# A change to a kernel

A Trainium2 kernel in raw Bass. Each change is traced through the code before it is run; then its result is given, and at the end why.

## The inputs

From the reference program:

~~~python
D_MODEL = 1024
BATCH = 1
SEQ = 2048
DEPTH = 1
CHUNK = 64
ROPE_THETA = 10000.0
A_HEADS = 8
A_KV_HEADS = 2
A_HEAD_DIM = 64
A_WINDOW = 128
A_WINDOW_CHUNKS = A_WINDOW // CHUNK
B_HEADS = 4
B_HEAD_DIM = 64
B_V_DIM = 2 * B_HEAD_DIM
Q_BLOCK = 128
N_GROUPS = 4
EXPERTS_PER_GROUP = 8
N_EXPERTS = N_GROUPS * EXPERTS_PER_GROUP
TOP_K = 2
EXPERT_FF = 512
ALPHA = (2.0 * DEPTH) ** 0.25
BETA = (8.0 * DEPTH) ** -0.25
LN_EPS = 1e-5
RMS_EPS = 1e-5
NEG_INF = -1e30
A_Q_W = A_HEADS * A_HEAD_DIM
A_KV_W = A_KV_HEADS * A_HEAD_DIM
B_QK_W = B_HEADS * 2 * B_HEAD_DIM
B_V_W = B_HEADS * B_V_DIM
GATE_W = 2 * D_MODEL
IN_SIZES = [A_Q_W, A_KV_W, A_KV_W, B_QK_W, B_QK_W, B_V_W, GATE_W]
IN_W = sum(IN_SIZES)
IN_SPLITS = [int(v) for v in np.cumsum(IN_SIZES[:-1])]
kernel_name = 'hybrid_swa_sink_diffattn_hmoe_deepnorm'
_drawn_inputs = setup_inputs
def setup_inputs(seed: int = 0) -> dict:
    key = jax.random.key(seed)
    ks = jax.random.split(key, 24)
    L, D = DEPTH, D_MODEL
    f32 = jnp.float32
    nrm = lambda k, shape, std: (jax.random.normal(k, shape, f32) * std)
    x = jax.random.normal(ks[0], (BATCH, SEQ, D), f32)
    offs = jax.random.randint(ks[1], (BATCH, 1), 0, 1024, dtype=jnp.int32)
    positions = (jnp.arange(SEQ, dtype=jnp.int32)[None, :] + offs).astype(jnp.int32)
    return {
        'x': x,
        'positions': positions,
        'w_in': nrm(ks[2], (L, D, IN_W), D ** -0.5),
        'b_gate': nrm(ks[3], (L, GATE_W), 0.02),
        'sinks': nrm(ks[4], (L, A_HEADS), 0.5),
        'lambda_q1': nrm(ks[5], (L, B_HEAD_DIM), 0.1),
        'lambda_k1': nrm(ks[6], (L, B_HEAD_DIM), 0.1),
        'lambda_q2': nrm(ks[7], (L, B_HEAD_DIM), 0.1),
        'lambda_k2': nrm(ks[8], (L, B_HEAD_DIM), 0.1),
        'subln_g': 1.0 + nrm(ks[9], (L, B_V_DIM), 0.02),
        'w_proj_a': nrm(ks[10], (L, A_Q_W, D), BETA * A_Q_W ** -0.5),
        'w_proj_b': nrm(ks[11], (L, B_V_W, D), BETA * B_V_W ** -0.5),
        'w_out': nrm(ks[12], (L, D, D), BETA * D ** -0.5),
        'ln1_g': 1.0 + nrm(ks[13], (L, D), 0.02),
        'ln1_b': nrm(ks[14], (L, D), 0.02),
        'w_group': nrm(ks[15], (L, D, N_GROUPS), D ** -0.5),
        'b_group': nrm(ks[16], (L, N_GROUPS), 0.01),
        'w_router': nrm(ks[17], (L, D, N_EXPERTS), D ** -0.5),
        'b_router': nrm(ks[18], (L, N_EXPERTS), 0.01),
        'w_gate_up': nrm(ks[19], (L, N_EXPERTS, D, 2 * EXPERT_FF), D ** -0.5),
        'w_down': nrm(ks[20], (L, N_EXPERTS, EXPERT_FF, D), BETA * EXPERT_FF ** -0.5),
        'ln2_g': 1.0 + nrm(ks[21], (L, D), 0.02),
        'ln2_b': nrm(ks[22], (L, D), 0.02),
    }
def setup_inputs(seed=0):
    import zlib
    import numpy as np
    out = dict(_drawn_inputs(seed))
    spreads = {}
    factors = {'b_gate': 8.0,
     'sinks': 200.0,
     'lambda_q1': 176.275,
     'lambda_k1': 3.495,
     'lambda_q2': 4.37,
     'lambda_k2': 5.533,
     'subln_g': 20.618,
     'b_group': 22.554,
     'b_router': 15.597,
     'ln2_g': 20.683,
     'ln2_b': 21.381,
     'w_proj_a': 4.61}
    for name, (base, spread) in spreads.items():
        noise = np.random.default_rng([zlib.crc32(name.encode()), seed]).standard_normal(out[name].shape)
        drawn = base * np.exp(spread * noise) if base else spread * noise
        out[name] = __import__('jax').numpy.asarray(drawn.astype(out[name].dtype))
    for name, factor in factors.items():
        out[name] = (out[name] * factor).astype(out[name].dtype)
    return out
~~~

## The kernel

This version passes the check below. Parts that the changes do not touch are left out, as marked.

~~~python
import math
from contextlib import ExitStack
import numpy as np
import concourse.bass as bass
from concourse import mybir
from concourse.alu_op_type import AluOpType as ALU
F32 = mybir.dt.float32
F32R = mybir.dt.float32r
I32 = mybir.dt.int32
ACT = mybir.ActivationFunctionType
AX = mybir.AxisListType
P = 128
SEQ = 2048
D = 1024
KD = D // P
NT = SEQ // P
# ... lines 17 to 23 left out
NG = 4
EPG = 8
NE = NG * EPG
FF = 512
ALPHA = 2.0 ** 0.25
EPS = 1e-5
NEG = -1e30
SCALE = HD ** -0.5
# ... lines 32 to 36 left out
QKV = A_Q + 2 * A_K + 2 * B_QK + B_V
GATE = 2 * D
BANK = 512
# ... lines 40 to 43 left out
MAXT = (2 * SEQ) // P + NE - 1
class Phase:
    def __init__(self, nc, name):
        self.nc, self.name, self.ctx, self.used = nc, name, ExitStack(), []
# ... lines 48 to 56 left out
    def sb(self, name, shape, dt=F32):
        return self.ctx.enter_context(self.nc.sbuf_tensor(f"{self.name}_{name}", shape, dt))
    def ps(self, name, shape, dt=F32):
        return self.ctx.enter_context(self.nc.psum_tensor(f"{self.name}_{name}", shape, dt))
    def sem(self, name):
        self.used.append(self.nc.alloc_semaphore(f"{self.name}_{name}"))
        return self.used[-1]
    def sems(self, name, n):
        return [self.sem(f"{name}{i}") for i in range(n)]
    def block(self):
        return self.ctx.enter_context(self.nc.Block())
def settled(eng, passed):
    eng.sem_inc(passed, 1)
# ... lines 70 to 73 left out
        zeroed, made = ph.sem("zeroed"), ph.sem("made")
# ... lines 75 to 82 left out
def prepare_phase(nc, w_in, positions, inv_freq, w_hi, w_lo, cos_t, sin_t, nsin_t):
    NB = 4
    POOL_LOW = (1, 4, 6)
# ... lines 86 to 91 left out
        raw = ph.sb("raw", [P, NB, QKV])
# ... lines 93 to 133 left out
            def link(ins):
                steps[0] += 1
                ins.then_inc(table_step, 1)
                dve.wait_ge(table_step, steps[0])
# ... lines 138 to 164 left out
def project_phase(nc, x, w_hi, w_lo, cos_t, sin_t, nsin_t, ident, xt_hi, xt_lo, qk_hi, qk_lo, v_hi, v_lo):
    HX = D // 2
    with Phase(nc, "j") as ph:
# ... lines 168 to 177 left out
        pg = [ph.ps(f"pg{j}", [P, BANK]) for j in range(5)]
        pt = [ph.ps(f"pt{j}", [P, BANK]) for j in range(2)]
        px = ph.ps("px", [P, HX])
# ... lines 181 to 184 left out
        scaled, rotated = ph.sem("scaled"), ph.sem("rotated")
        transposed, qk_hi_done, qk_lo_done = ph.sem("transposed"), ph.sem("qk_hi_done"), ph.sem("qk_lo_done")
        stored = ph.sem("stored")
# ... lines 188 to 192 left out
            def load(t, u):
                sp.dma_start(x_in[:, u, :], x[0, bass.ts(t, P), :]).then_inc(x_loaded[u], 16)
            def store(t, u):
                sp.wait_ge(x_lo, 2 * t + 3)
                sp.dma_start(xt_hi[bass.ds(t, 1)], f(xh[:, u, :])).then_inc(x_stored[u], 16)
                sp.dma_start(xt_lo[bass.ds(t, 1)], f(xl[:, u, :])).then_inc(x_stored[u], 16)
# ... lines 199 to 320 left out
        def _(dve):
# ... lines 322 to 329 left out
            def tile(t, i, u, last):
# ... lines 331 to 333 left out
                def rotate(r):
# ... lines 335 to 348 left out
                    last = nc.vector.tensor_tensor(out[:, :, 1, :], src[:, :, 0, :],
# ... lines 350 to 380 left out
        raw = ph.sb("raw", [P, 2, GATE])
        w_hi = ph.sb("w_hi", [P, KD, GATE], F32R)
        w_lo = ph.sb("w_lo", [P, KD, GATE], F32R)
        xh = ph.sb("xh", [P, 2, D], F32R)
        xl = ph.sb("xl", [P, 2, D], F32R)
        bias = ph.sb("bias", [P, GATE])
        out = ph.sb("out", [P, GATE])
        pg = [ph.ps(f"pg{j}", [P, BANK]) for j in range(8)]
        w_loaded, w_his, w_los = ph.sems("w_loaded", 2), ph.sem("w_his"), ph.sem("w_los")
        x_loaded, b_loaded = ph.sems("x_loaded", 2), ph.sem("b_loaded")
        product, biased, gated, stored = ph.sem("product"), ph.sem("biased"), ph.sem("gated"), ph.sem("stored")
# ... lines 392 to 395 left out
            def load(t, u):
                sp.dma_start(f(xh[:, u, :]), xt_hi[bass.ds(t, 1)]).then_inc(x_loaded[u], 16)
                sp.dma_start(f(xl[:, u, :]), xt_lo[bass.ds(t, 1)]).then_inc(x_loaded[u], 16)
# ... lines 399 to 493 left out
        raw = ph.sb("raw", [P, 2, D])
# ... lines 495 to 502 left out
        scores, maxed, summed, exped = ph.sem("scores"), ph.sem("maxed"), ph.sem("summed"), ph.sem("exped")
        turned, t_hi, t_lo, pv, scaled = (ph.sem(n) for n in ("turned", "t_hi", "t_lo", "pv", "scaled"))
        added, stored = ph.sem("added"), ph.sems("stored", 2)
# ... lines 506 to 533 left out
            def store(t, u):
                sp.wait_ge(added, 2 * t + 2)
                sp.dma_start(oa[bass.ts(t, P), :], o[:, u].rearrange("p g h d -> p (g h d)")).then_inc(stored[u], 16)
            def step(s, u):
                sp.wait_ge(scores, 2 * s + 2)
                load_qk(s + 2, u)
                sp.wait_ge(pv, 2 * s)
                load_v(s + 1, 1 - u)
                store(s - 1, 1 - u)
# ... lines 543 to 705 left out
def diff_attention_phase(nc, lambdas, ident, qk_hi, qk_lo, v_hi, v_lo, ob):
# ... lines 707 to 711 left out
    before = [sum(groups[:i]) for i in range(NQ + 1)]
# ... lines 713 to 727 left out
    with Phase(nc, "b") as ph:
# ... lines 729 to 757 left out
        pv, scaled, added, stored = ph.sem("pv"), ph.sem("scaled"), ph.sem("added"), ph.sems("stored", 2)
        lam_loaded, lam_step, lam_ready, mask_step = ph.sem("lam_loaded"), ph.sem("lam_step"), ph.sem("lam_ready"), ph.sem("mask_step")
        maxed, inverted, coefed = ph.sem("maxed"), ph.sem("inverted"), ph.sem("coefed")
# ... lines 761 to 887 left out
        def _(dve):
# ... lines 889 to 917 left out
            def invert(h, i):
                u, k = i % (AHEAD + 1), NQ * h + i
                dve.wait_ge(exped, MAPS * (k + 1))
                if i > AHEAD:
                    dve.wait_ge(scaled, k + 2 - AHEAD)
                nc.vector.reciprocal(inv[:, u, :], sums[:, u, :]).then_inc(inverted, 1)
# ... lines 924 to 939 left out
            with dve.Fori(0, B_HEADS) as h:
# ... lines 941 to 949 left out
                for n, (i, g) in enumerate(steps):
# ... lines 951 to 962 left out
# ... lines 963 to 969 stand in the diff
        xin = ph.sb("xin", [P, 2, D])
# ... lines 971 to 976 left out
        gam = ph.sb("gam", [P, D])
        bet = ph.sb("bet", [P, D])
        sg = ph.sb("sg", [P, BV])
        eps = ph.sb("eps", [P, 1])
        ss, rt, ri = (ph.sb(n, [P, B_HEADS]) for n in ("ss", "rt", "ri"))
        st = ph.sb("st", [P, 2, 6])
        mv = ph.sb("mv", [P, 2])
        sd, rs = ph.sb("sd", [P, 1]), ph.sb("rs", [P, 1])
        pt = ph.ps("pt", [P, D])
        psa, psb, psw = ph.ps("psa", [P, D]), ph.ps("psb", [P, D]), ph.ps("psw", [P, D])
        passed = ph.sem("passed")
        vec_in, vec_step = ph.sem("vec_in"), ph.sem("vec_step")
        oin_in, gt_in, xin_in = ph.sems("oin_in", 2), ph.sems("gt_in", 2), ph.sems("xin_in", 2)
        squared, rooted, normed, rms_step, norm_step = (ph.sem(n) for n in ("squared", "rooted", "normed", "rms_step", "norm_step"))
# ... lines 991 to 994 left out
        var_done, sd_done, centred, affine = (ph.sem(n) for n in ("var_done", "sd_done", "centred", "affine"))
        out_step, stored = ph.sem("out_step"), ph.sems("stored", 2)
# ... lines 997 to 999 left out
        def over_steps(eng, step):
            step(0, 0, 0)
            step(1, 0, 1)
            with eng.Fori(1, NT // 2 - 1) as i:
                for u in range(2):
                    step(2 * i + u, i, u)
            for t in range(NT - 2, NT + 2):
                step(t, t // 2, t % 2)
# ... lines 1008 to 1019 left out
            def step(t, k, u):
                if is_tile(t + 2):
                    sp.wait_ge(ab_turned, t + 1)
                    load_o(t + 2, u)
                if is_tile(t - 1) and is_tile(t + 1):
                    sp.wait_ge(gated_b, t)
                    load_g(t + 1, 1 - u)
                if is_tile(t - 2) and is_tile(t):
                    sp.wait_ge(y_done, t - 1)
                    load_x(t, u)
# ... lines 1030 to 1035 left out
        def _(pe):
# ... lines 1037 to 1072 left out
            over_steps(pe, step)
        @block.scalar
# ... lines 1075 to 1081 stand in the diff
            def high_ab(t):
                act.wait_ge(ab_turned, t + 1)
                nc.scalar.activation(abh[:], pt[:], ACT.Copy).then_inc(ab_hi, 1)
            def step(t, k, u):
                if is_tile(t - 1):
                    act.wait_ge(m_turned, t)
                    nc.scalar.activation(mh[:], pt[:], ACT.Copy).then_inc(m_hi, 1)
                if is_tile(t + 1):
                    root(t + 1)
                if is_tile(t - 2):
                    act.wait_ge(var_done, t - 1)
                    nc.scalar.activation(sd[:], mv[:, 1:2], ACT.Sqrt, bias=eps[:]).then_inc(sd_done, 1)
                if is_tile(t + 1):
                    high_ab(t + 1)
# ... lines 1096 to 1106 stand in the diff
            pool.wait_ge(vec_in, 48)
            def step(t, k, u):
                if is_tile(t - 2):
                    pool.wait_ge(centred, t - 1)
                    nc.gpsimd.tensor_tensor(y[:, u, :], y[:, u, :], gam[:], ALU.mult).then_inc(out_step, 1)
                    pool.wait_ge(out_step, t - 1)
                    nc.gpsimd.tensor_tensor(y[:, u, :], y[:, u, :], bet[:], ALU.add).then_inc(affine, 1)
                if is_tile(t):
                    pool.wait_ge(gated_b, t + 1)
                    nc.gpsimd.tensor_tensor(pa[:], pa[:], pb[:], ALU.add).then_inc(mixed, 1)
            over_steps(pool, step)
        @block.vector
        def _(dve):
# ... lines 1120 to 1138 left out
                nc.vector.tensor_tensor(abl[:], pt[:], f(abh[:]), ALU.subtract).then_inc(ab_lo, 1)
# ... lines 1140 to 1146 stand in the diff
                nc.vector.bn_stats(st[:, 1, :], y[:, u, BANK:]).then_inc(norm_step, 1)
# ... lines 1148 to 1154 left out
            def step(t, k, u):
                if is_tile(t - 1):
                    dve.wait_ge(m_hi, t)
                    nc.vector.tensor_tensor(ml[:], pt[:], f(mh[:]), ALU.subtract).then_inc(m_lo, 1)
                if is_tile(t + 1):
                    rms(t + 1, k + u, 1 - u)
                if is_tile(t - 2):
                    norm(t - 2, k - 1, u)
                if is_tile(t):
                    dve.wait_ge(a_done, t + 1)
                    dve.wait_ge(gt_in[u], 16 * (k + 1))
                    nc.vector.tensor_tensor(pa[:], psa[:], gt[:, u, 0:D], ALU.mult).then_inc(gated_a, 1)
                    dve.wait_ge(b_done, t + 1)
                    nc.vector.tensor_tensor(pb[:], psb[:], gt[:, u, D:], ALU.mult).then_inc(gated_b, 1)
                if is_tile(t + 1):
                    low_ab(t + 1)
# ... lines 1171 to 1177 stand in the diff
    with Phase(nc, "r") as ph:
        xin = ph.sb("xin", [P, B, D])
# ... lines 1180 to 1186 left out
        br = ph.sb("br", [P, NL])
# ... lines 1188 to 1195 stand in the diff
        o1, o2, both, wide = (ph.sb(n, [P, NT, NG, EPG]) for n in ("o1", "o2", "both", "wide"))
        before = ph.sb("before", [P, NT + 1, NE])
        place = ph.sb("place", [P, NT, NE])
        cnt, cnt_f, tiles, first, ones32 = ph.sb("cnt", [P, NE], I32), *(ph.sb(n, [P, NE]) for n in ("cnt_f", "tiles", "first", "ones32"))
        incl = ph.sb("incl", [P, NE])
        base = ph.sb("base", [P, NE])
# ... lines 1202 to 1206 left out
        pc = ph.ps("pc", [P, NE])
        lt_done, folded, fold_step = ph.sem("lt_done"), ph.sem("folded"), ph.sem("fold_step")
# ... lines 1209 to 1215 stand in the diff
            with nc.allow_non_contiguous_dma("short rows of the router's weights"):
                sp.dma_start(wr[:, :, 0:NG], w_group[0].rearrange("(k p) n -> p k n", p=P)).then_inc(w_loaded, 16)
# ... lines 1218 to 1225 stand in the diff
                    sp.dma_start(xin[:, u, :], x1[bass.ts(B * i + u, P), :]).then_inc(loaded[u], 16)
            for n in range(raw.shape[1]):
# ... lines 1228 to 1230 left out
        def _(pool):
# ... lines 1232 to 1234 left out
            nc.gpsimd.affine_select(out=tri[:], in_=tri[:], compare_op=ALU.is_ge, fill=0.0, base=-1,
                                    pattern=[[1, P]], channel_multiplier=-1).then_inc(consts, 1)
            nc.gpsimd.iota(desc_i[:], [[-1, EPG]], base=EPG, channel_multiplier=0).then_inc(consts, 1)
# ... lines 1238 to 1254 stand in the diff
            pe.sem_inc(turned, B)
# ... lines 1256 to 1295 left out
        def _(act):
# ... lines 1297 to 1313 left out
            nc.scalar.activation(e2[:], e2[:], ACT.Exp).then_inc(exp_out, 1)
        @block.vector
# ... lines 1316 to 1321 stand in the diff
                dve.wait_ge(folded, i + 1)
                nc.vector.tensor_tensor(lg[:, B * i:B * (i + 1), :], pl[:], br[:].unsqueeze(1).to_broadcast([P, B, NL]), ALU.add).then_inc(logits, 1)
# ... lines 1324 to 1334 left out
            step = [0]
            def link(ins):
                step[0] += 1
                ins.then_inc(chain, 1)
                dve.wait_ge(chain, step[0])
# ... lines 1340 to 1348 stand in the diff
                link(tt(key[:], key[:], desc[:, 0:n].unsqueeze(1).to_broadcast([P, NT, n]), ALU.mult))
                link(red(km[:], key[:], axis=AX.X, op=ALU.max))
# ... lines 1351 to 1368 left out
            ins.then_inc(counted, 1)
# ... lines 1370 to 1379 stand in the diff
            link(ts(cnt[:], cnt[:], 7, None, ALU.arith_shift_right))
            link(nc.vector.tensor_copy(tiles[:], cnt[:]))
# ... lines 1382 to 1387 left out
            link(tt(place[:], pp[:], base[:].unsqueeze(1).to_broadcast([P, NT, NE]), ALU.add))
            for c, o in enumerate((o1, o2)):
# ... lines 1390 to 1396 stand in the diff
    KF = FF // P
    NS = KD + KF
    PIECES = 2
    HP = FF // PIECES
    HX = D // 2
    with Phase(nc, "e") as ph:
# ... lines 1403 to 1408 left out
        h = ph.sb("h", [P, FF])
# ... lines 1410 to 1419 stand in the diff
        passed = ph.sem("passed")
        tab_in, tab_turned, tab_done = ph.sem("tab_in"), ph.sem("tab_turned"), ph.sem("tab_done")
        raw_in = ph.sems("raw_in", NS)
        w_hi, w_lo, w_lo_pool = ph.sem("w_hi"), ph.sem("w_lo"), ph.sem("w_lo_pool")
# ... lines 1424 to 1438 stand in the diff
        def wait_low(eng, e, s):
# ... lines 1440 to 1443 left out
        def low(eng, e, s, done):
            eng.wait_ge(w_hi, NS * e + s + 1)
            (nc.gpsimd if done is w_lo_pool else nc.vector).tensor_tensor(
                wl[:, slot(e, s), :], raw[:, s:s + 1, :], f(wh[:, slot(e, s), :]), ALU.subtract).then_inc(done, 1)
        def piece(p):
# ... lines 1449 to 1480 stand in the diff
                with pool.If(b0 + 1 < b1):
# ... lines 1482 to 1502 stand in the diff
                    at = half * HX + c
# ... lines 1504 to 1539 left out
            with pe.Fori(0, NE) as e:
                b0, b1 = tiles(pe, e)
                with pe.Fori(b0, b1) as g:
# ... lines 1543 to 1550 left out
                    turn_x(g + 1, 1)
# ... lines 1552 to 1558 stand in the diff
                        act.wait_ge(raw_in[s], 16 * e)
                    if s >= EARLY:
                        if s < KD:
                            act.wait_ge(up_done, PIECES * b0 + 1)
                        else:
                            act.wait_ge(down_done, b0 + 1)
                    nc.scalar.activation(wh[:, slot(e, s), :], raw[:, s:s + 1, :], ACT.Copy).then_inc(w_hi, 1)
# ... lines 1566 to 1574 stand in the diff
# ... lines 1575 to 1582 left out
            def expert(e, last):
                b0, b1 = tiles(act, e)
                tile(b0, None if last else e + 1)
                with act.If(b0 + 1 < b1):
# ... lines 1587 to 1593 stand in the diff
            high(0, 0, range(NS))
            with act.Fori(0, NE - 1) as e:
                b1 = expert(e, False)
                high(e + 1, b1, range(EARLY, LATE_X))
# ... lines 1598 to 1614 stand in the diff
# ... lines 1615 to 1633 left out
            def expert(e, last):
                b0, b1 = tiles(dve, e)
                tile(b0, None if last else e + 1)
                with dve.If(b0 + 1 < b1):
                    with dve.Fori(b0 + 1, b1) as g:
                        low_x(g, 1)
                        result(g - 1)
                        tile(g)
# ... lines 1642 to 1649 stand in the diff
            for s in VECTOR_LOW:
                low(dve, 0, s, w_lo)
            with dve.Fori(0, NE - 1) as e:
                b1 = expert(e, False)
                for s in range(EARLY, NS):
# ... lines 1655 to 1658 left out
                    low(dve, e + 1, s, w_lo)
# ... lines 1660 to 1788 stand in the diff
    xt_hi, xt_lo = dram("xt_hi", (NT, P, D)), dram("xt_lo", (NT, P, D))
    qk_hi, qk_lo = dram("qk_hi", (NPIECE, P, SEQ)), dram("qk_lo", (NPIECE, P, SEQ))
    v_hi, v_lo = dram("v_hi", (NT, P, VW)), dram("v_lo", (NT, P, VW))
    gates = dram("gates", (SEQ, GATE))
    with ExitStack() as ctx:
        ident = ctx.enter_context(nc.sbuf_tensor("ident", [P, P], F32))
        constants_phase(nc, ident, None)
        with Phase(nc, "qkv") as ph:
            w_hi = ph.sb("w_hi", [P, KD, QKV], F32R)
            w_lo = ph.sb("w_lo", [P, KD, QKV], F32R)
# ... lines 1799 to 1801 left out
        gates_phase(nc, a["w_in"], a["b_gate"], xt_hi, xt_lo, gates)
# ... lines 1803 to 1829 stand in the diff
_INS = ["x", "positions", "w_in", "b_gate", "sinks", "lambda_q1", "lambda_k1", "lambda_q2", "lambda_k2", "subln_g",
# ... lines 1831 to 1844 left out
~~~

## The check

Each version is built for the chip and then run in the instruction-level simulator with its race detector on. The run must end, and the outputs must be finite and agree with the reference within bounds. A version can fail by a data race, a semaphore race, a deadlock, NaN or inf, wrong values, a read of memory that it has not written, or a refusal by the build. The simulator fills memory that was never written with NaN and refuses most reads of bytes that still belong to an earlier tile.

## Change 1, to the kernel above

~~~diff
--- before.py
+++ after.py
@@ -963,7 +963,7 @@
                     for made in scores_at[n]:
                         copies(h, *made)
                     copied_blocks = [j for j, c in scores_at[n] if c == groups[j] - 1]
-def merge_phase(nc, ident, w_hi, w_lo, oa, ob, gates, x, subln_g, ln_g, ln_b, x1):
+def merge_phase(nc, ident, w_hi, w_lo, oa, ob, gates, x, subln_g, ln_g, ln_b, x1, acc):
     KA, KB = A_Q // P, B_V // P
     with Phase(nc, "m") as ph:
         gt = ph.sb("gt", [P, 2, GATE])
@@ -1075,7 +1075,7 @@
         def _(act):
             act.wait_ge(vec_step, 2)
             for u in range(2):
-                act.sem_inc(stored[u], 16)
+                act.sem_inc(stored[u], 32)
             def root(t):
                 act.wait_ge(squared, t + 1)
                 nc.scalar.activation(rt[:], ss[:], ACT.Sqrt, bias=eps[:], scale=1.0 / BV).then_inc(rooted, 1)
@@ -1096,11 +1096,12 @@
                 if is_tile(t - 2):
                     act.wait_ge(affine, t - 1)
                     act.dma_start(x1[bass.ts(t - 2, P), :], y[:, u, :]).then_inc(stored[u], 16)
+                    act.dma_start(acc[bass.ts(t - 2, P), :], y[:, u, :]).then_inc(stored[u], 16)
             root(0)
             high_ab(0)
             over_steps(act, step)
             for u in range(2):
-                act.wait_ge(stored[u], 16 * (NT // 2 + 1))
+                act.wait_ge(stored[u], 32 * (NT // 2 + 1))
         @block.gpsimd
         def _(pool):
             nc.gpsimd.memset(eps[:], EPS).then_inc(vec_step, 1)
@@ -1140,7 +1141,7 @@
             def norm(t, k, u):
                 dve.wait_ge(w_done, t + 1)
                 dve.wait_ge(xin_in[u], 16 * (k + 1))
-                dve.wait_ge(stored[u], 16 * (k + 1))
+                dve.wait_ge(stored[u], 32 * (k + 1))
                 nc.vector.scalar_tensor_tensor(y[:, u, :], xin[:, u, :], ALPHA, psw[:], ALU.mult, ALU.add).then_inc(y_done, 1)
                 dve.wait_ge(y_done, t + 1)
                 nc.vector.bn_stats(st[:, 0, :], y[:, u, 0:BANK])
@@ -1171,7 +1172,7 @@
             rms(0, 0, 0)
             low_ab(0)
             over_steps(dve, step)
-def route_phase(nc, ident, x1, w_group, b_group, w_router, b_router, slots, wts, bounds, slot_token, raw, load_raw):
+def route_phase(nc, ident, x1, w_group, b_group, w_router, b_router, bounds, slot_pair, x1_pad, raw, load_raw):
     NL = NG + NE
     B = BANK // P
     NBATCH = NT // B
@@ -1188,8 +1189,10 @@
         lg = ph.sb("lg", [P, NT, NL])
         tri, ones = ph.sb("tri", [P, P]), ph.sb("ones", [P, P])
         desc_i, desc = ph.sb("desc_i", [P, EPG], I32), ph.sb("desc", [P, EPG])
-        tok_i, tok = ph.sb("tok_i", [P, NT], I32), ph.sb("tok", [P, NT])
-        zero = ph.sb("zero", [MAXT + 1, P])
+        tok_i, pair = ph.sb("tok_i", [P, NT], I32), ph.sb("pair", [P, NT, 2, 2])
+        spare_i, spare = ph.sb("spare_i", [MAXT + 1, P], I32), ph.sb("spare", [MAXT + 1, P, 2])
+        zero = ph.sb("zero", [P, D])
+        slots = ph.sb("slots", [P, 2, NT], I32)
         gm, km, z, pg, m1, m2, e2, rr = (ph.sb(n, [P, NT, 1]) for n in ("gm", "km", "z", "pg", "m1", "m2", "e2", "rr"))
         gk, gsel, gexp = (ph.sb(n, [P, NT, NG]) for n in ("gk", "gsel", "gexp"))
         el, ek, sel1, sel2, el2 = (ph.sb(n, [P, NT, EPG]) for n in ("el", "ek", "sel1", "sel2", "el2"))
@@ -1209,7 +1212,7 @@
         loaded, w_loaded, consts, split = ph.sems("loaded", B), ph.sem("w_loaded"), ph.sem("consts"), ph.sem("split")
         turned, t_hi, t_lo, product, logits = (ph.sem(n) for n in ("turned", "t_hi", "t_lo", "product", "logits"))
         chain, exp_in, exp_out, counted, zeroed, scattered = (ph.sem(n) for n in ("chain", "exp_in", "exp_out", "counted", "zeroed", "scattered"))
-        placed, raw_in = ph.sem("placed"), ph.sem("raw_in")
+        placed, raw_in, spared = ph.sem("placed"), ph.sem("raw_in"), ph.sem("spared")
         block = ph.block()
         @block.sync
         def _(sp):
@@ -1218,8 +1221,10 @@
                 sp.dma_start(wr[:, :, NG:], w_router[0].rearrange("(k p) n -> p k n", p=P)).then_inc(w_loaded, 16)
             sp.dma_start(br[:, 0:NG], b_group.to_broadcast([P, NG])).then_inc(w_loaded, 16)
             sp.dma_start(br[:, NG:], b_router.to_broadcast([P, NE])).then_inc(w_loaded, 16)
-            sp.wait_ge(consts, 7)
-            sp.dma_start(slot_token.rearrange("(t p) n -> t (p n)", p=P), zero[:]).then_inc(zeroed, 16)
+            sp.wait_ge(consts, 8)
+            sp.dma_start(x1_pad, zero[:]).then_inc(zeroed, 16)
+            sp.wait_ge(spared, 2)
+            sp.dma_start(slot_pair.rearrange("(t p) n -> t (p n)", p=P), spare[:].rearrange("t p n -> t (p n)")).then_inc(zeroed, 16)
             with sp.Fori(0, NBATCH) as i:
                 for u in range(B):
                     sp.wait_ge(turned, B * i + u + 1)
@@ -1238,17 +1243,18 @@
             nc.gpsimd.iota(tok_i[:], [[P, NT]], base=0, channel_multiplier=1).then_inc(consts, 1)
             nc.gpsimd.memset(ones32[:], 1.0).then_inc(consts, 1)
             nc.gpsimd.memset(zero[:], 0.0).then_inc(consts, 1)
+            nc.gpsimd.iota(spare_i[:], [[1, P]], base=SEQ, channel_multiplier=0).then_inc(consts, 1)
             nc.gpsimd.memset(fold[:], 0.0).then_inc(fold_step, 1)
             for part in range(2):
                 pool.wait_ge(fold_step, part + 1)
                 nc.gpsimd.affine_select(out=fold[:], in_=fold[:], compare_op=ALU.not_equal, fill=1.0, base=-part * NL,
                                         pattern=[[-1, NL]], channel_multiplier=1).then_inc(fold_step, 1)
-            pool.wait_ge(zeroed, 16)
+            pool.wait_ge(zeroed, 32)
             pool.wait_ge(placed, 1)
             for t in range(NT):
                 for c in range(2):
-                    pool.indirect_dma_start(out=slot_token, out_offset=bass.IndirectOffsetOnAxis(ap=slots[:, c, t:t + 1], axis=0),
-                                            in_=tok[:, t:t + 1], in_offset=None).then_inc(scattered, 16)
+                    pool.indirect_dma_start(out=slot_pair, out_offset=bass.IndirectOffsetOnAxis(ap=slots[:, c, t:t + 1], axis=0),
+                                            in_=pair[:, t, c, :], in_offset=None).then_inc(scattered, 16)
             pool.wait_ge(scattered, 16 * 2 * NT)
         @block.tensor
         def _(pe):
@@ -1316,6 +1322,9 @@
         def _(dve):
             dve.sem_inc(t_lo, 2)
             dve.sem_inc(logits, 1)
+            dve.wait_ge(consts, 8)
+            nc.vector.memset(spare[:, :, 1], 0.0).then_inc(spared, 1)
+            nc.vector.tensor_copy(spare[:, :, 0], spare_i[:]).then_inc(spared, 1)
             dve.wait_ge(split, 1)
             nc.vector.tensor_tensor(wr_lo, wr[:], f(wr_hi), ALU.subtract).then_inc(split, 1)
             def read(i):
@@ -1340,9 +1349,9 @@
             def over(ap, n):
                 return ap.to_broadcast([P, NT, n])
             tt, ts, red = nc.vector.tensor_tensor, nc.vector.tensor_scalar, nc.vector.tensor_reduce
-            dve.wait_ge(consts, 7)
             link(nc.vector.tensor_copy(desc[:], desc_i[:]))
-            link(nc.vector.tensor_copy(tok[:], tok_i[:]))
+            link(nc.vector.tensor_copy(pair[:, :, 0, 0], tok_i[:]))
+            link(nc.vector.tensor_copy(pair[:, :, 1, 0], tok_i[:]))
             def first_of_best(vals, best, key, sel, n):
                 link(red(best[:], vals, axis=AX.X, op=ALU.max))
                 link(tt(key[:], vals, over(best[:], n), ALU.is_equal))
@@ -1370,10 +1379,10 @@
             dve.wait_ge(exp_out, 2)
             link(red(z[:], gexp[:], axis=AX.X, op=ALU.add))
             link(nc.vector.reciprocal(pg[:], z[:]))
-            link(ts(rr[:], e2[:], 1.0, None, ALU.add))
+            link(ts(rr[:], e2[:], 1.0, ALPHA, ALU.add, ALU.mult))
             link(nc.vector.reciprocal(rr[:], rr[:]))
-            link(tt(wts[:, 0, :].unsqueeze(2), pg[:], rr[:], ALU.mult))
-            link(tt(wts[:, 1, :].unsqueeze(2), wts[:, 0, :].unsqueeze(2), e2[:], ALU.mult))
+            link(tt(pair[:, :, 0, 1:2], pg[:], rr[:], ALU.mult))
+            link(tt(pair[:, :, 1, 1:2], pair[:, :, 0, 1:2], e2[:], ALU.mult))
             dve.wait_ge(product, NBATCH + 1)
             link(ts(cnt_f[:], pc[:], float(P - 1), None, ALU.add))
             link(nc.vector.tensor_copy(cnt[:], cnt_f[:]))
@@ -1390,7 +1399,7 @@
                 link(tt(wide[:].rearrange("p t g e -> p t (g e)"), o[:].rearrange("p t g e -> p t (g e)"), place[:], ALU.mult))
                 link(red(slot_f[:, c, :].unsqueeze(2), wide[:].rearrange("p t g e -> p t (g e)"), axis=AX.X, op=ALU.add))
             nc.vector.tensor_copy(slots[:], slot_f[:]).then_inc(placed, 1)
-def expert_phase(nc, ident, x1, slot_token, bounds, raw, load_raw, ys):
+def expert_phase(nc, ident, x1, slot_pair, bounds, raw, load_raw, acc):
     EARLY = 4
     LATE_X = 6
     POOL_LOW = (1, 2, 3)
@@ -1410,10 +1419,11 @@
         hh = ph.sb("hh", [P, FF], F32R)
         hl = ph.sb("hl", [P, FF], F32R)
         yo = ph.sb("yo", [P, D])
-        zero = ph.sb("zero", [P, D])
-        tab = ph.sb("tab", [MAXT + 1, P])
+        tab = ph.sb("tab", [MAXT + 1, P, 2])
         idx = ph.sb("idx", [P, MAXT + 1], I32)
-        idx1 = ph.sb("idx1", [P, 1], I32)
+        weight = ph.sb("weight", [P, MAXT + 1])
+        idx_in = ph.sb("idx_in", [P, 1], I32)
+        idx_out = ph.sb("idx_out", [P, 1], I32)
         p_gate, p_up = ph.ps("p_gate", [P, FF]), [ph.ps(f"p_up{p}", [P, BANK]) for p in range(PIECES)]
         py, px = ph.ps("py", [P, D]), ph.ps("px", [P, HX])
         phh = [ph.ps(f"phh{p}", [P, BANK]) for p in range(PIECES)]
@@ -1424,15 +1434,13 @@
         picked, gathered, x_turned, x_hi, x_lo = (ph.sem(n) for n in ("picked", "gathered", "x_turned", "x_hi", "x_lo"))
         gate_done, up_done, silu_done, h_done, h_turned, h_hi, h_lo = (
             ph.sem(n) for n in ("gate_done", "up_done", "silu_done", "h_done", "h_turned", "h_hi", "h_lo"))
-        down_done, y_out, stored = ph.sem("down_done"), ph.sem("y_out"), ph.sem("stored")
-        zeroed, rest = ph.sem("zeroed"), ph.sem("rest")
+        down_done, y_out, added, picked_out = ph.sem("down_done"), ph.sem("y_out"), ph.sem("added"), ph.sem("picked_out")
+        zeroed = ph.sem("zeroed")
         block = ph.block()
-        def tiles(eng, e):
-            b0 = eng.value_load(bounds[0:1, bass.ds(e, 1)], min_val=0, max_val=MAXT - 1)
+        def tiles(eng, e, least=0):
+            b0 = eng.value_load(bounds[0:1, bass.ds(e, 1)], min_val=least, max_val=MAXT - 1)
             b1 = eng.value_load(bounds[0:1, bass.ds(e + 1, 1)], min_val=1, max_val=MAXT)
             return b0, b1
-        def all_tiles(eng):
-            return eng.value_load(bounds[0:1, NE:NE + 1], min_val=NE, max_val=MAXT)
         def slot(e, s):
             return bass.ds(s + (EARLY * (e % 2) if s < EARLY else EARLY), 1)
         VECTOR_LOW = [s for s in range(NS) if s not in POOL_LOW]
@@ -1449,32 +1457,38 @@
             return slice(p * HP, (p + 1) * HP)
         @block.sync
         def _(sp):
-            sp.dma_start(tab[:], slot_token.rearrange("(t p) n -> t (p n)", p=P)).then_inc(tab_in, 16)
-            sp.wait_ge(zeroed, 1)
-            n = all_tiles(sp)
-            with sp.Fori(0, n) as _g:
-                sp.sem_inc(rest, 16)
-            with sp.Fori(n, MAXT + 1) as g:
-                sp.dma_start(ys[bass.ts(g, P), :], zero[:]).then_inc(rest, 16)
+            sp.dma_start(tab[:].rearrange("t p n -> t (p n)"), slot_pair.rearrange("(t p) n -> t (p n)", p=P)).then_inc(tab_in, 16)
             with sp.Fori(0, NE - 1) as e:
                 for s in range(NS):
                     wait_low(sp, e, s)
                     load_raw(sp, raw, e + 1, s).then_inc(raw_in[s], 16)
-            sp.wait_ge(rest, (MAXT + 1) * 16)
         @block.gpsimd
         def _(pool):
-            nc.gpsimd.memset(zero[:], 0.0).then_inc(zeroed, 1)
+            nc.gpsimd.memset(yo[:], 0.0).then_inc(zeroed, 1)
+            pool.wait_ge(zeroed, 1)
+            settled(pool, passed)
+            pool.dma_start(acc[SEQ:, :], yo[:]).then_inc(added, 16)
             def gather(g):
                 settled(pool, passed)
-                nc.gpsimd.tensor_copy(idx1[:], idx[:, bass.ds(g, 1)]).then_inc(picked, 1)
+                nc.gpsimd.tensor_copy(idx_in[:], idx[:, bass.ds(g, 1)]).then_inc(picked, 1)
                 pool.wait_ge(picked, g + 1)
                 settled(pool, passed)
                 pool.indirect_dma_start(out=xg[:], out_offset=None, in_=x1,
-                                        in_offset=bass.IndirectOffsetOnAxis(ap=idx1[:, 0:1], axis=0)).then_inc(gathered, 16)
-            def expert(e, last):
-                b0, b1 = tiles(pool, e)
+                                        in_offset=bass.IndirectOffsetOnAxis(ap=idx_in[:, 0:1], axis=0)).then_inc(gathered, 16)
+            def add_rows(g):
+                settled(pool, passed)
+                nc.gpsimd.tensor_copy(idx_out[:], idx[:, bass.ds(g, 1)]).then_inc(picked_out, 1)
+                pool.wait_ge(picked_out, g + 1)
+                pool.wait_ge(y_out, g + 2)
+                settled(pool, passed)
+                pool.indirect_dma_start(out=acc, out_offset=bass.IndirectOffsetOnAxis(ap=idx_out[:, 0:1], axis=0),
+                                        in_=yo[:], in_offset=None, compute_op=ALU.add).then_inc(added, 16)
+            def expert(e, first, last):
+                b0, b1 = (0, tiles(pool, e)[1]) if first else tiles(pool, e, least=1)
                 pool.wait_ge(x_turned, 2 * b0 + 2)
                 gather(b0 + 1)
+                if not first:
+                    add_rows(b0 - 1)
                 if not last:
                     for s in POOL_LOW:
                         low(pool, e + 1, s, w_lo_pool)
@@ -1482,21 +1496,28 @@
                     with pool.Fori(b0 + 1, b1) as g:
                         pool.wait_ge(x_turned, 2 * g + 2)
                         gather(g + 1)
+                        add_rows(g - 1)
                 return b1
-            pool.wait_ge(tab_done, 1)
+            pool.wait_ge(tab_done, 2)
             gather(0)
             for s in POOL_LOW:
                 low(pool, 0, s, w_lo_pool)
-            with pool.Fori(0, NE - 1) as e:
-                expert(e, False)
-            b1 = expert(NE - 1, True)
+            expert(0, True, False)
+            with pool.Fori(1, NE - 1) as e:
+                expert(e, False, False)
+            b1 = expert(NE - 1, False, True)
+            add_rows(b1 - 1)
             pool.wait_ge(gathered, 16 * (b1 + 1))
+            pool.wait_ge(added, 16 * (b1 + 1))
+            settled(pool, passed)
         @block.tensor
         def _(pe):
             pe.sem_inc(up_done, 1)
             pe.sem_inc(down_done, 1)
             pe.wait_ge(tab_in, 16)
-            nc.tensor.transpose(px[:, 0:MAXT + 1], tab[:], ident[0:MAXT + 1, 0:MAXT + 1]).then_inc(tab_turned, 1)
+            for n in range(2):
+                last = nc.tensor.transpose(px[:, n * (MAXT + 1):(n + 1) * (MAXT + 1)], tab[:, :, n], ident[0:MAXT + 1, 0:MAXT + 1])
+            last.then_inc(tab_turned, 1)
             def turn_x(g, half):
                 pe.wait_ge(x_lo, 2 * g + half + 1)
                 for c in range(0, HX, P):
@@ -1552,7 +1573,6 @@
                     down(g, e, 1).then_inc(down_done, 1)
         @block.scalar
         def _(act):
-            act.sem_inc(stored, 16)
             def high(e, b0, slices):
                 for s in slices:
                     if not (isinstance(e, int) and e == 0):
@@ -1566,9 +1586,6 @@
             def high_x(g, half):
                 act.wait_ge(x_turned, 2 * g + half + 1)
                 nc.scalar.activation(xh[:, half * HX:(half + 1) * HX], px[:], ACT.Copy).then_inc(x_hi, 1)
-            def store(g):
-                act.wait_ge(y_out, g + 2)
-                act.dma_start(ys[bass.ts(g, P), :], yo[:]).then_inc(stored, 16)
             def tile(g, early_of=None):
                 act.wait_ge(gate_done, g + 1)
                 nc.scalar.activation(act_g[:], p_gate[:], ACT.Silu).then_inc(silu_done, 1)
@@ -1587,7 +1604,6 @@
                     with act.Fori(b0 + 1, b1) as g:
                         high_x(g, 1)
                         tile(g)
-                        store(g - 1)
                 return b1
             high_x(0, 0)
             high_x(0, 1)
@@ -1598,17 +1614,14 @@
                 high_x(b1, 1)
                 high(e + 1, b1, range(LATE_X, KD))
                 high(e + 1, b1, range(KD, NS))
-                store(b1 - 1)
             b1 = expert(NE - 1, True)
             high_x(b1, 1)
-            store(b1 - 1)
-            act.wait_ge(stored, 16 * (b1 + 1))
-            settled(act, passed)
         @block.vector
         def _(dve):
             dve.wait_ge(tab_turned, 1)
             nc.vector.tensor_copy(idx[:], px[:, 0:MAXT + 1]).then_inc(tab_done, 1)
-            dve.wait_ge(tab_done, 1)
+            nc.vector.tensor_copy(weight[:], px[:, MAXT + 1:2 * (MAXT + 1)]).then_inc(tab_done, 1)
+            dve.wait_ge(tab_done, 2)
             dve.sem_inc(x_lo, 1)
             def low_x(g, half):
                 dve.wait_ge(x_hi, 2 * g + half + 1)
@@ -1642,8 +1655,8 @@
                 return b1
             def result(g):
                 dve.wait_ge(down_done, g + 2)
-                dve.wait_ge(stored, 16 * (g + 1))
-                nc.vector.tensor_scalar(yo[:], py[:], 1.0, None, ALU.mult).then_inc(y_out, 1)
+                dve.wait_ge(added, 16 * (g + 1))
+                nc.vector.tensor_scalar(yo[:], py[:], weight[:, bass.ds(g, 1)], None, ALU.mult).then_inc(y_out, 1)
             dve.sem_inc(y_out, 1)
             low_x(0, 0)
             low_x(0, 1)
@@ -1660,129 +1673,93 @@
             b1 = expert(NE - 1, True)
             low_x(b1, 1)
             result(b1 - 1)
-def combine_phase(nc, x1, ys, slots, wts, ln_g, ln_b, out):
+def final_phase(nc, acc, ln_g, ln_b, out):
     NB = 4
     with Phase(nc, "o") as ph:
-        xin, y1, y2, z = (ph.sb(n, [P, NB, D]) for n in ("xin", "y1", "y2", "z"))
-        sl = ph.sb("sl", [P, NB, 2, 1], I32)
-        ww = ph.sb("ww", [P, NB, 2, 1])
+        z = ph.sb("z", [P, NB, D])
         gam, bet = ph.sb("gam", [P, D]), ph.sb("bet", [P, D])
         st, mv = ph.sb("st", [P, NB, 2, 6]), ph.sb("mv", [P, NB, 2])
         sd, rs, shift = (ph.sb(n, [P, NB]) for n in ("sd", "rs", "shift"))
         eps = ph.sb("eps", [P, 1])
         passed = ph.sem("passed")
         vec_in, eps_set, loaded = ph.sem("vec_in"), ph.sem("eps_set"), ph.sems("loaded", NB)
-        picked, got = ph.sem("picked"), ph.sems("got", NB)
-        scaled, weighed, first_in, summed, counted = (ph.sem(n) for n in ("scaled", "weighed", "first_in", "summed", "counted"))
-        var_done, sd_done, inverted, shifted, normed, times, finished = (
-            ph.sem(n) for n in ("var_done", "sd_done", "inverted", "shifted", "normed", "times", "finished"))
+        counted, var_done, sd_done, inverted, shifted, normed, times, finished = (
+            ph.sem(n) for n in ("counted", "var_done", "sd_done", "inverted", "shifted", "normed", "times", "finished"))
         stored = ph.sems("stored", NB)
         block = ph.block()
-        def over_steps(eng, step):
-            def static(t):
-                step(t, lambda j: ((t - j) % NB, (t - j) // NB) if 0 <= t - j < NT else None)
-            for t in range(NB):
-                static(t)
-            with eng.Fori(1, NT // NB) as i:
-                for v in range(NB):
-                    step(NB * i + v, lambda j, v=v: ((v - j) % NB, i + (v - j) // NB))
-            for t in range(NT, NT + NB + 1):
-                static(t)
         @block.sync
         def _(sp):
+            def load(t):
+                sp.dma_start(z[:, t % NB, :], acc[t * P:(t + 1) * P, :]).then_inc(loaded[t % NB], 16)
+            def store(t):
+                sp.wait_ge(finished, t + 1)
+                sp.dma_start(out[0, t * P:(t + 1) * P, :], z[:, t % NB, :]).then_inc(stored[t % NB], 16)
+            for t in range(NB):
+                load(t)
             for src, dst in ((ln_g, gam), (ln_b, bet)):
                 sp.dma_start(dst[:], src.to_broadcast([P, D])).then_inc(vec_in, 16)
+            for t in range(NT):
+                store(t)
+                if t >= 1 and t + NB - 1 < NT:
+                    sp.wait_ge(stored[(t - 1) % NB], 16 * ((t - 1) // NB + 1))
+                    load(t + NB - 1)
             for b in range(NB):
-                sp.sem_inc(stored[b], 16)
-            def step(t, of):
-                if of(0):
-                    b, k = of(0)
-                    if of(NB):
-                        sp.wait_ge(scaled, t - NB + 1)
-                    sp.dma_start(xin[:, b, :], x1[bass.ts(t, P), :]).then_inc(loaded[b], 16)
-                if of(4):
-                    b, k = of(4)
-                    sp.wait_ge(finished, t - 3)
-                    sp.dma_start(out[0, bass.ts(t - 4, P), :], z[:, b, :]).then_inc(stored[b], 16)
-            over_steps(sp, step)
-            for b in range(NB):
-                sp.wait_ge(stored[b], 16 * (NT // NB + 1))
+                sp.wait_ge(stored[b], 16 * (NT // NB))
         @block.gpsimd
         def _(pool):
             pool.wait_ge(vec_in, 32)
-            def step(t, of):
-                if of(0):
-                    b, k = of(0)
-                    if of(NB):
-                        pool.wait_ge(summed, t - NB + 1)
-                        settled(pool, passed)
-                    nc.gpsimd.tensor_copy(sl[:, b, :, :], slots[:, :, bass.ds(t, 1)]).then_inc(picked, 1)
-                    pool.wait_ge(picked, t + 1)
-                    settled(pool, passed)
-                    for c, y in enumerate((y1, y2)):
-                        pool.indirect_dma_start(out=y[:, b, :], out_offset=None, in_=ys,
-                                                in_offset=bass.IndirectOffsetOnAxis(ap=sl[:, b, c, :], axis=0)).then_inc(got[b], 16)
-                if of(4):
-                    b, k = of(4)
-                    pool.wait_ge(times, t - 3)
-                    nc.gpsimd.tensor_tensor(z[:, b, :], z[:, b, :], bet[:], ALU.add).then_inc(finished, 1)
-            over_steps(pool, step)
+            for t in range(NT):
+                zb = z[:, t % NB, :]
+                pool.wait_ge(times, t + 1)
+                nc.gpsimd.tensor_tensor(zb, zb, bet[:], ALU.add).then_inc(finished, 1)
         @block.scalar
         def _(act):
             act.wait_ge(eps_set, 1)
-            def step(t, of):
-                if of(1):
-                    b, k = of(1)
-                    act.wait_ge(loaded[b], 16 * (k + 1))
-                    act.wait_ge(stored[b], 16 * (k + 1))
-                    nc.scalar.activation(z[:, b, :], xin[:, b, :], ACT.Copy, scale=ALPHA).then_inc(scaled, 1)
-                if of(2):
-                    b, k = of(2)
-                    act.wait_ge(var_done, t - 1)
-                    nc.scalar.activation(sd[:, b:b + 1], mv[:, b, 1:2], ACT.Sqrt, bias=eps[:]).then_inc(sd_done, 1)
-                if of(3):
-                    b, k = of(3)
-                    act.wait_ge(shifted, t - 2)
-                    nc.scalar.activation(z[:, b, :], z[:, b, :], ACT.Identity, bias=shift[:, b:b + 1],
-                                         scale=rs[:, b:b + 1]).then_inc(normed, 1)
-            over_steps(act, step)
+            def root(t):
+                b = t % NB
+                act.wait_ge(var_done, t + 1)
+                nc.scalar.activation(sd[:, b:b + 1], mv[:, b, 1:2], ACT.Sqrt, bias=eps[:]).then_inc(sd_done, 1)
+            root(0)
+            for t in range(NT):
+                b = t % NB
+                if t + 1 < NT:
+                    root(t + 1)
+                act.wait_ge(shifted, t + 1)
+                nc.scalar.activation(z[:, b, :], z[:, b, :], ACT.Identity, bias=shift[:, b:b + 1],
+                                     scale=rs[:, b:b + 1]).then_inc(normed, 1)
         @block.vector
         def _(dve):
-            nc.vector.memset(eps[:], EPS).then_inc(eps_set, 1)
+            nc.vector.memset(eps[:], EPS / (ALPHA * ALPHA)).then_inc(eps_set, 1)
             dve.wait_ge(vec_in, 32)
-            def step(t, of):
-                if of(2):
-                    b, k = of(2)
-                    zb = z[:, b, :]
-                    nc.vector.tensor_copy(ww[:, b, :, :], wts[:, :, bass.ds(t - 2, 1)]).then_inc(weighed, 1)
-                    dve.wait_ge(weighed, t - 1)
-                    dve.wait_ge(scaled, t - 1)
-                    dve.wait_ge(got[b], 32 * (k + 1))
-                    nc.vector.scalar_tensor_tensor(zb, y1[:, b, :], ww[:, b, 0, :], zb, ALU.mult, ALU.add).then_inc(first_in, 1)
-                    dve.wait_ge(first_in, t - 1)
-                    nc.vector.scalar_tensor_tensor(zb, y2[:, b, :], ww[:, b, 1, :], zb, ALU.mult, ALU.add).then_inc(summed, 1)
-                    dve.wait_ge(summed, t - 1)
-                    nc.vector.bn_stats(st[:, b, 0, :], z[:, b, 0:BANK])
-                    nc.vector.bn_stats(st[:, b, 1, :], z[:, b, BANK:]).then_inc(counted, 1)
-                if of(3):
-                    b, k = of(3)
-                    dve.wait_ge(sd_done, t - 2)
-                    nc.vector.reciprocal(rs[:, b:b + 1], sd[:, b:b + 1]).then_inc(inverted, 1)
-                if of(2):
-                    b, k = of(2)
-                    dve.wait_ge(counted, t - 1)
-                    settled(dve, passed)
-                    nc.vector.bn_aggr(mv[:, b, :], st[:, b, :, :]).then_inc(var_done, 1)
-                if of(3):
-                    b, k = of(3)
-                    dve.wait_ge(inverted, t - 2)
-                    nc.vector.scalar_tensor_tensor(shift[:, b:b + 1], mv[:, b, 0:1], -1.0, rs[:, b:b + 1],
-                                                   ALU.mult, ALU.mult).then_inc(shifted, 1)
-                if of(4):
-                    b, k = of(4)
-                    dve.wait_ge(normed, t - 3)
-                    nc.vector.tensor_tensor(z[:, b, :], z[:, b, :], gam[:], ALU.mult).then_inc(times, 1)
-            over_steps(dve, step)
+            def count(t):
+                b = t % NB
+                dve.wait_ge(loaded[b], 16 * (t // NB + 1))
+                nc.vector.bn_stats(st[:, b, 0, :], z[:, b, 0:BANK])
+                nc.vector.bn_stats(st[:, b, 1, :], z[:, b, BANK:]).then_inc(counted, 1)
+            def average(t):
+                b = t % NB
+                dve.wait_ge(counted, t + 1)
+                nc.vector.bn_aggr(mv[:, b, :], st[:, b, :, :]).then_inc(var_done, 1)
+            def invert(t):
+                b = t % NB
+                dve.wait_ge(sd_done, t + 1)
+                nc.vector.reciprocal(rs[:, b:b + 1], sd[:, b:b + 1]).then_inc(inverted, 1)
+                dve.wait_ge(inverted, t + 1)
+                nc.vector.scalar_tensor_tensor(shift[:, b:b + 1], mv[:, b, 0:1], -1.0, rs[:, b:b + 1],
+                                               ALU.mult, ALU.mult).then_inc(shifted, 1)
+            def times_gamma(t):
+                zb = z[:, t % NB, :]
+                dve.wait_ge(normed, t + 1)
+                nc.vector.tensor_tensor(zb, zb, gam[:], ALU.mult).then_inc(times, 1)
+            for t in range(NT + 2):
+                if t < NT:
+                    count(t)
+                if 1 <= t <= NT:
+                    invert(t - 1)
+                if t < NT:
+                    average(t)
+                if t >= 2:
+                    times_gamma(t - 2)
 def program(nc, a, out, phases=99):
     def dram(name, shape):
         return nc.dram_tensor(name, shape, F32, kind="Internal").ap()
@@ -1803,27 +1780,24 @@
         ob = dram("ob", (SEQ, B_V))
         diff_attention_phase(nc, [a["lambda_q1"], a["lambda_k1"], a["lambda_q2"], a["lambda_k2"]], ident, qk_hi, qk_lo, v_hi, v_lo, ob)
         oa = dram("oa", (SEQ, A_Q))
-        x1 = dram("x1", (SEQ, D))
+        x1, acc = dram("x1", (SEQ + P, D)), dram("acc", (SEQ + P, D))
         w_slices = [(a[w], k) for w in ("w_proj_a", "w_proj_b", "w_out") for k in range(a[w].shape[1] // P)]
         with Phase(nc, "mw") as ph:
             w_hi = ph.sb("w_hi", [P, len(w_slices), D], F32R)
             w_lo = ph.sb("w_lo", [P, len(w_slices), D], F32R)
             window_attention_phase(nc, a["sinks"], ident, qk_hi, qk_lo, v_hi, v_lo, oa, w_slices, w_hi, w_lo)
-            merge_phase(nc, ident, w_hi, w_lo, oa, ob, gates, a["x"], a["subln_g"], a["ln1_g"], a["ln1_b"], x1)
-        slots = ctx.enter_context(nc.sbuf_tensor("slots", [P, 2, NT], I32))
-        wts = ctx.enter_context(nc.sbuf_tensor("wts", [P, 2, NT], F32))
+            merge_phase(nc, ident, w_hi, w_lo, oa, ob, gates, a["x"], a["subln_g"], a["ln1_g"], a["ln1_b"], x1, acc)
         bounds = ctx.enter_context(nc.sbuf_tensor("bounds", [P, NE + 1], I32))
-        slot_token = dram("slot_token", ((MAXT + 1) * P, 1))
-        ys = dram("ys", ((MAXT + 1) * P, D))
+        slot_pair = dram("slot_pair", ((MAXT + 1) * P, 2))
         def load_raw(sp, raw, e, s):
             src, k = (a["w_gate_up"], s) if s < KD else (a["w_down"], s - KD)
             return sp.dma_start(raw[:, s, :], src[0, bass.ds(e, 1), k * P:(k + 1) * P, :].rearrange("a p n -> p (a n)"))
         with Phase(nc, "rw") as ph:
             raw = ph.sb("raw", [P, KD + FF // P, D])
-            route_phase(nc, ident, x1, a["w_group"], a["b_group"], a["w_router"], a["b_router"], slots, wts, bounds, slot_token,
-                        raw, load_raw)
-            expert_phase(nc, ident, x1, slot_token, bounds, raw, load_raw, ys)
-        combine_phase(nc, x1, ys, slots, wts, a["ln2_g"], a["ln2_b"], out)
+            route_phase(nc, ident, x1, a["w_group"], a["b_group"], a["w_router"], a["b_router"], bounds, slot_pair,
+                        x1[SEQ:, :], raw, load_raw)
+            expert_phase(nc, ident, x1, slot_pair, bounds, raw, load_raw, acc)
+        final_phase(nc, acc, a["ln2_g"], a["ln2_b"], out)
 def rotary_frequencies():
     exponent = np.arange(0, HD, 2, dtype=np.float32) / np.float32(HD)
     return (np.float32(1.0) / np.float32(10000.0) ** exponent).astype(np.float32)[None]
~~~

### Trace

1. Hunks in order.
   - Merge: each `y` tile now goes to both `x1` and `acc`; `stored[u]` counts by 32.
   - Route: `pair`, `spare_i`, `spare`, a [P, D] `zero`, local `slots`, semaphore `spared`; `consts` rises to 8, `zeroed` to 32; scatters carry two floats; weights are divided by `ALPHA`.
   - Expert: `tab` gains a last dimension, `weight`, `idx_in` and `idx_out` appear, `ys` and its stores go, and Pool adds rows into `acc` under `added`.
   - `combine_phase` becomes a static `final_phase`. `x1` and `acc` have SEQ + P rows.

2. Do the merge counts match? `stored[u]` starts at 32, and each tile adds 16 + 16. `norm` waits for `32 * (k + 1)`: k=0 needs 32, k=1 needs 64, k=7 needs 256. The end needs 32 * 9 = 288 = 32 + 8 * 32. Each wait is for the full total of both DMAs, and the next pair on that slot is issued only after that wait. The shared semaphore cannot pass early.

3. Who writes the padding? `spare[:, :, 0]` comes from `spare_i`, which is SEQ + p in each of the 64 rows; `spare[:, :, 1]` is zero. SP waits for `spared` 2. Both table DMAs add to `zeroed`, and Pool waits for the whole 32. `x1_pad` is `x1[SEQ:, :]`, 128 rows by 1024, the shape of `zero`. Every padding gather therefore reads written rows.

4. Can the earlier `dve.wait_ge(consts, 8)` hang? The added iota is on Pool after `zero` and before Pool's `fold`, `zeroed` and `placed` waits. The printed constants need nothing from Vector. The moved wait still precedes the reads of `desc_i` and `tok_i`. `pair` gets index fields in two copies and weight fields in two products, all linked before `placed`. The scatter source is [P, 2], matching a row of `slot_pair`.

5. Is the arithmetic equivalent? `rr` becomes 1 / (ALPHA * (e2 + 1)); the second weight is the first times e2. `acc` becomes x1 + routed / ALPHA, hence the old sum divided by ALPHA. Its variance is divided by ALPHA squared, and `EPS / (ALPHA * ALPHA)` scales the epsilon alike. The normalised result is unchanged.

6. Does the table turn fit? Two transposes write columns 0 to 63 and 64 to 127 of `px`, 512 bytes of its 2 KiB bank. A clear of the written bits by the second does not clear data, by the Trainium skill's PSUM page. Vector copies both parts, waits for `tab_done` 2, and only then gives `x_lo` its initial count, so `px` is not reused under those reads. Pool also waits for 2.

7. Do duplicate destinations lose additions? A token has two different experts, so its row occurs once within one expert's tile. A padding entry at p names SEQ + p, also once. Across tiles, `result(g)` waits for `added >= 16 * (g + 1)` before it raises `y_out`, and `add_rows(g)` waits for `y_out >= g + 2`. At g=0 the pad DMA gives 16, then `y_out` is 2. At g=1 the wait is 32, so add 0 is complete. At the last g=b1-1 it is 16*b1. The accumulates are serial, as the Trainium skill's DMA page demands for accumulates on the same bytes.

8. Is `yo` safe? The memset is waited for by `zeroed`, its DMA into `acc[SEQ:]` is counted by `added` 16, and `result(0)` waits for that. Later overwrites wait for the preceding add. `acc[0:SEQ]` was fully stored before merge ended.

9. Can Pool deadlock? Expert 0 uses b0=0 and skips the add. With b1=1 it gathers 1, lowers its slices and leaves. Expert 1 gathers 2, then adds 0. That add needs `result(0)`, which Vector runs at the end of expert 0's trip, behind `low_x(1, 1)` and expert 1's lows. Gather 1 and Pool's lows for expert 1 were already issued. In a long expert, at g=2, gather 3 precedes add 1, and Vector's `low_x(2, 1)` needs only gather 2. At the tail `add_rows(b1 - 1)` makes b1 adds, so `added` reaches 16 * (b1 + 1). `least=1` is right if every expert has a tile.

10. Is `idx_out` overwritten while add g-1 still reads it? The copy for g precedes `pool.wait_ge(y_out, g + 2)`, so completion of add g-1 is not what orders it. At g=1, `x_turned` does not carry that completion in the printed lines either. The DMA is issued from GpSimd, whose Q7 cores compute the descriptors before data moves, by the Trainium skill; the index read would then belong to Pool's own instruction, ahead of the copy in queue order, with `settled` between. The skill does not say outright when indices are consumed. This stays the weakest point of ordering.

11. Is the dynamic `weight[:, bass.ds(g, 1)]` legal? It is an fp32 [P, 1] SBUF scalar beside one PSUM tensor, which VectorE permits. The old combine copied such a column to a static place first; the skill states no prohibition on a register-held scalar address. A residual build risk remains.

12. Do the final phase's slots hold? `load(4)` follows the wait for `stored[0]` 16, and `load(15)` one for `stored[3]` 48. Vector's `count(t)` waits for 16, 32, 48, 64. `st`, `mv`, `sd`, `rs` and `shift` repeat after four tiles. `sd_done`, `inverted` and `normed` are waited for before tile t + 4 reuses them. The old `settled` before `bn_aggr` is gone. The second `bn_stats` carries `counted` and follows the first on Vector's strict FIFO, so its completion covers both.

13. Space: route grows by 3.5 KiB for `zero`, 1.5 KiB for the spares and a little for `pair`; its total cannot be formed. Expert shrinks, since a 4 KiB `zero` leaves and under 1 KiB arrives.

14. Forecast: counts, values and accumulation order close. The riskiest new access is the scatter-add into `acc`, closed by `dve.wait_ge(added, 16 * (g + 1))`. The open doubts are the index reuse of step 10 and the scalar address of step 11; neither is a certain fault, so a pass is the more likely outcome.

Verdict before the run: it passes the check (chance of passing: 62 in 100).

### Result

The version failed with a data race.

~~~text
RaceCondition: Single-core race (core 0)
WRITE(e_idx_out) without proper synchronization with prior op READ(e_idx_out) that updates e_added to 32, but this WRITE only waited on e_added >= 16 since its last clear or decrement (288 increments before that are not counted).
Prior Instruction I-8154 :  PL DMACopy out=[dt.float32@acc_set:[[1024, 2176], [1, 1024]]] in=[dt.float32@e_yo_set:[[1024, 128], [1, 1024]], dt.int32@e_idx_out_set:[[1, 128], [1, 1]], R[Pool_last_index_8152]] queue=qPoolDynamic mode=Copy oob_is_err=True cce_op=AluOpType.add single_packet=False ant_dge_precooked=False  update:S[e_added]+=16
Current Instruction I-8213 :  PL TensorCopy out=[dt.int32@e_idx_out_set:[[1, 128], [1, 1]]] in=[dt.int32@e_idx_set:R[Pool_tmp_8218][[64, 128], [1, 1]]]  update:S[e_picked_out]++1
  Fi
~~~

## Trying a fix

Step 10 found this: I-8213 is the copy into `idx_out`, I-8154 the preceding scatter-add, whose read of `idx_out` ends with `added` at 32 while the copy has only 16 behind it. The copy must follow `y_out >= g + 2`, which carries `added >= 16 * (g + 1)`.

~~~diff
--- before.py
+++ after.py
@@ -1477,8 +1477,8 @@
                                         in_offset=bass.IndirectOffsetOnAxis(ap=idx_in[:, 0:1], axis=0)).then_inc(gathered, 16)
             def add_rows(g):
+                pool.wait_ge(y_out, g + 2)
                 settled(pool, passed)
                 nc.gpsimd.tensor_copy(idx_out[:], idx[:, bass.ds(g, 1)]).then_inc(picked_out, 1)
                 pool.wait_ge(picked_out, g + 1)
-                pool.wait_ge(y_out, g + 2)
                 settled(pool, passed)
                 pool.indirect_dma_start(out=acc, out_offset=bass.IndirectOffsetOnAxis(ap=idx_out[:, 0:1], axis=0),
~~~

At g=1 `result(1)` waits for `added` 32 before raising `y_out` to 3, so the moved copy follows add 0; the same arithmetic holds for every g. No count or space changes, and nothing that `result(g)` needs waits for `picked_out`, so no cycle appears. `idx_in` is already guarded through `x_turned`. The remaining risk is a fault later in the program, in the final phase, that this race hid; a pass is likely. Chance of passing: 85 in 100.

The patched version passed the check.

The run confirms the cure, in simulation and not on a chip; it gives up the index copy's overlap with the wait for `y_out`. "must follow" is too strong: a direct wait for `added` would serve. "nothing that `result(g)` needs waits for `picked_out`" is false: add g-1 waits for `picked_out` g, raised by its own earlier copy, so no cycle. The guard of `idx_in` through `x_turned` rests on left-out lines.

## Why change 1 failed

Rule, from the message: an indirect DMA reads its index tile until its completion increment, and a later write of that tile must be ordered behind that increment. Before the change there was no scatter-add in the expert phase and no `idx_out`.

Chip: unclear. The Trainium skill's GPSIMD page says consecutive Pool instructions are no barrier between cores, and its DMA page has cores 0 and 1 build the descriptors. Whether the next copy can reach indices still in use is not shown by the run.

The trace in hindsight. Step 10 reached the exact place and found that neither `y_out` nor `x_turned` orders the copy for g=1. It then let the pair go on "ahead of the copy in queue order", taking issue order on Pool for completion and assuming that the index read ends with descriptor generation. The printed code gave no ground for that without a run: `.then_inc(added, 16)` is the DMA's only completion signal, and `picked_out` counts only the copies. The GPSIMD page's warning about consecutive Pool instructions was not heeded either.

Step 14 then ranked the `acc` scatter-add first, though step 7 had closed it.

Step 9 places `result(0)` behind expert 1's lows, but that call in Vector's loop is in left-out lines. The last line of the trip is `low(dve, e + 1, s, w_lo)` itself, so the call cannot stand behind all of those lows. Step 11's doubt about building the scalar address is settled: the failing version built, and the patched version keeps that address and passes. The counts recomputed in steps 2, 7, 12 and 13 hold.

To carry over. Where an indirect DMA takes its offsets from a single reused tile, check that the next write of that tile stands after a wait carrying the previous DMA's completion; the same wait placed between that write and the next DMA protects the data buffer but not the index tile.
